# A change to a kernel

A Trainium2 kernel in raw Bass. Each change is traced through the code before it is run; then its result is given, and at the end why.

## The inputs

From the reference program:

~~~python
D_MODEL = 1024
BATCH = 1
SEQ = 1024
DEPTH = 2
DEC_BATCH = 8
DEC_SEQ = 8
PAST_LEN = 1024
PAGE_SIZE = 128
N_META = 16
N_MIXERS = 2
N_POOL_LAYERS = (DEPTH + 1) // 2
N_MLA_LAYERS = DEPTH // 2
POOL_WINDOWS = (2, 4, 8, 16)
N_POOL_GROUPS = len(POOL_WINDOWS)
POOL_GROUP = D_MODEL // N_POOL_GROUPS
POOL_STATE = max(POOL_WINDOWS) - 1
N_HEADS = 8
QK_NOPE = 128
QK_ROPE = 64
V_HEAD = 128
Q_LORA = D_MODEL // 2
KV_LORA = D_MODEL // 4
KV_ROW = KV_LORA + QK_ROPE
ROPE_THETA = 10000.0
SOFTMAX_SCALE = (QK_NOPE + QK_ROPE) ** -0.5
Q_BLOCK = 128
D_FF = -(-(8 * D_MODEL) // (3 * 256)) * 256
ALPHA = (2 * DEPTH) ** 0.25
BETA = (8 * DEPTH) ** -0.25
LN_EPS = 1e-5
RMS_EPS = 1e-6
NEG_INF = -1e30
kernel_name = "hybrid_pool_mla_deepnorm_step"
~~~

The reference program's inputs, by name, type and shape:

~~~text
x_prompt: float32 [1, 1024, 1024]
x_sample: float32 [8, 8, 1024]
state_pool_l0: float32 [8, 15, 1024]
cache_mla_l1: float32 [80, 128, 320]
state_pool_l2: float32 [8, 15, 1024]
cache_mla_l3: float32 [80, 128, 320]
page_table: int32 [8, 8]
meta_tokens: float32 [16, 1024]
pool_w: float32 [1, 4, 256, 256]
pool_scale: float32 [1, 1024]
mla_w_dq: float32 [1, 1024, 512]
mla_g_q: float32 [1, 512]
mla_w_uq: float32 [1, 512, 8, 192]
mla_w_dkv: float32 [1, 1024, 320]
mla_g_kv: float32 [1, 256]
mla_w_uk: float32 [1, 256, 8, 128]
mla_w_uv: float32 [1, 256, 8, 128]
mla_w_o: float32 [1, 1024, 1024]
ffn_w_gate: float32 [2, 1024, 2816]
ffn_w_up: float32 [2, 1024, 2816]
ffn_w_down: float32 [2, 2816, 1024]
ln_g: float32 [2, 2, 1024]
ln_b: float32 [2, 2, 1024]
~~~

## The kernel

This version passes the check below. Parts that the changes do not touch are left out, as marked.

~~~python
from contextlib import ExitStack
import concourse.bass as bass
from concourse import mybir
F32 = mybir.dt.float32
F32R = mybir.dt.float32r
BF16 = mybir.dt.bfloat16
I32 = mybir.dt.int32
ALU = mybir.AluOpType
ACT = mybir.ActivationFunctionType
AX_X = mybir.AxisListType.X
AX_XY = mybir.AxisListType.XY
P = 128
D = 1024
DC = D // P
SEQ = 1024
META = 16
NSEQ = 8
NEW = 8
NS = NSEQ * NEW
PAST = 1024
PAGE = 128
NPAGE = PAST // PAGE
KEYS = SEQ + META
TOK = KEYS + NS
NT = 9
# ... lines 26 to 30 left out
H = 8
NOPE = 128
ROPE = 64
HALF = ROPE // 2
VH = 128
QL = 512
QC = QL // P
KVL = 256
KC = KVL // P
ROW = KVL + ROPE
# ... lines 41 to 56 left out
BANKS = 4
SHARE_FIRST = [(1, 1, 0)] * 4 + [(0, 1, 0)] * 3 + [(0, 0, 0)] * 2
SHARE_ODD = [(0, 1, 1), (0, 2, 1), (1, 1, 1), (0, 1, 1), (0, 2, 2), (1, 2, 1), (1, 2, 1), (1, 1, 1), (0, 1, 1)]
# ... lines 60 to 65 stand in the diff
def cols(t):
    return slice(t * P, t * P + rows(t))
def hybrid_trunk(nc, a):
    ctx = ExitStack()
    with ctx:
        BASE = 16512
        def place(name, shape, dt, offset):
            return nc.alloc_sbuf_tensor_at(name, shape, dt, offset=BASE + offset)
        def run_of(start, *specs):
            made, at = [], start
            for name, shape, dt in specs:
                made.append(place(name, shape, dt, at))
                n = 2 if dt == BF16 else 4
                for k in shape[1:]:
                    n *= k
                at += (n + 31) // 32 * 32
            assert at + BASE <= 229368, (specs[-1][0], at)
            return made, at
        def sem(name):
            return ctx.enter_context(nc.semaphore(name))
        (XR, XH, XL, GB, RAWG, RAWD, OT8, IDF, IDB, MASK, MASK8, COS, SIN, BNS, MV, SD, RS, NM, EPS, EPR,
         PTAB), FREE = run_of(
            0,
# ... lines 89 to 95 stand in the diff
            ("EPS", [P, 1], F32), ("EPR", [P, 1], F32), ("PTAB", [1, NSEQ * NPAGE], I32))
        XH_AT = NT * D * 4
        XL_AT = XH_AT + DC * TOK * 4
        (WGH, WGL, WDH, WDL), FFN_H = run_of(
# ... lines 100 to 106 left out
        (PW, PLT, ST, BC, BP, BM, B8, BS, PSC, CST), _ = run_of(
            FFN_H,
            ("PW", [P, NG, 2, GC], F32), ("PLT", [P, 2, DC, P], F32), ("ST", [P, D], F32),
            ("BC", [P, NG, P], F32), ("BP", [P, NG, P], F32), ("BM", [P, NG, P], F32),
            ("B8", [P, NG, TAIL], F32), ("BS", [P, NG, TAIL], F32), ("PSC", [P, NG, GC], F32),
            ("CST", [P, P + NEW], F32))
        (WKH, WKL, WDH2, WDL2), _ = run_of(
            FFN_END, ("WKH", [P, DC, ROW], F32R), ("WKL", [P, DC, ROW], F32R),
            ("WDH2", [P, D], F32R), ("WDL2", [P, D], F32R))
# ... lines 116 to 122 left out
        MT = place("MT", [P, DC, TOK], F32, XH_AT)
# ... lines 124 to 130 left out
        (QLT, QPS), FREE2 = run_of(
            FREE, ("QLT", [P, KC, NSEQ, H, NEW], F32),
            ("QPS", [ROPE, NSEQ, H, NEW], F32))
        (QR, QT1, QT2, QO), _ = run_of(
            FREE2, ("QR", [P, 2, H, 2, HALF], F32),
            ("QT1", [P, H, 2, HALF], F32), ("QT2", [P, H, 2, HALF], F32), ("QO", [P, 2, H, 2, HALF], F32))
        (QTH, KTH, VT, PR, PTS, ORW, WUQ, WUK, WUV, WOP, KRH, KRL, MX, SM, RI), _ = run_of(
            FREE2,
            ("QTH", [P, 2, TOK], F32R), ("KTH", [P, 2, KEYS], F32R), ("VT", [P, NCH, 2, VH], F32),
            ("PR", [P, 2, NCH * P], F32), ("PTS", [P, 2, NCH, P], F32), ("ORW", [P, 2, VH], F32),
# ... lines 141 to 155 stand in the diff
        ps = ctx.enter_context(nc.psum_tensor("ps", [P, 8, 512], F32))
        def start_at_one(eng, *sems):
            for x in sems:
                eng.sem_inc(x, 1)
        def slot(s):
            return (s + 1) % 3
        def bank2(b, r, n=1024):
            return ps[0:r, b:b + 2, :].rearrange("p a b -> p (a b)")[:, 0:n]
        s_in = [sem(f"s_x{t}") for t in range(NT)]
        s_band, s_cst, s_pw, s_cast, s_scaled = sem("s_band"), sem("s_cst"), sem("s_pw"), sem("s_cast"), sem("s_scaled")
        s_pool, s_pla, s_pld, s_pmm = sem("s_pool"), sem("s_pla"), sem("s_pld"), sem("s_pmm")
        s_row = [sem(f"s_row{k}") for k in range(4)]
        s_gb, s_bs, s_mv, s_sd, s_rs, s_xn, s_lp, s_lv, s_xr, s_tr, s_xh, s_xl = [sem(n) for n in (
            "s_gb", "s_bs", "s_mv", "s_sd", "s_rs", "s_xn", "s_lp", "s_lv", "s_xr", "s_tr", "s_xh", "s_xl")]
        s_out, s_eps, s_past_pe, s_past_dve = sem("s_out"), sem("s_eps"), sem("s_past_pe"), sem("s_past_dve")
        s_y = sem("s_y")
        f_raw, f_rawd = [sem(f"f_raw{l}") for l in (0, 1)], [sem(f"f_rawd{l}") for l in (0, 1)]
        f_ghi, f_glo = [sem(f"f_ghi{l}") for l in (0, 1)], [sem(f"f_glo{l}") for l in (0, 1)]
        f_dhi, f_dlo = [sem(f"f_dhi{l}") for l in (0, 1)], [sem(f"f_dlo{l}") for l in (0, 1)]
        f_gmm, f_umm = [sem(f"f_gmm{l}") for l in (0, 1)], [sem(f"f_umm{l}") for l in (0, 1)]
        f_sil, f_hf = [sem(f"f_sil{l}") for l in (0, 1)], [sem(f"f_hf{l}") for l in (0, 1)]
        f_hh, f_hl = [sem(f"f_hh{l}") for l in (0, 1)], [sem(f"f_hl{l}") for l in (0, 1)]
        f_dmm = [sem(f"f_dmm{l}") for l in (0, 1)]
        m_wl, m_whi, m_wlo, m_g = sem("m_wl"), sem("m_whi"), sem("m_wlo"), sem("m_g")
        m_row = [sem("m_row0"), sem("m_row1")]
        m_kmm, m_qmm, m_cp, m_sq, m_sd, m_ri = (sem("m_kmm"), sem("m_qmm"), sem("m_cp"), sem("m_sq"),
                                                sem("m_sd"), sem("m_ri"))
        m_nrm, m_rt, m_ro, m_dup, m_tr, m_eva, m_evd = (sem("m_nrm"), sem("m_rt"), sem("m_ro"), sem("m_dup"),
                                                        sem("m_tr"), sem("m_eva"), sem("m_evd"))
        q_w, q_mm, q_cp, q_rt, q_ro, q_tr, q_ev, q_t8, q_e8 = [sem(n) for n in (
            "q_w", "q_mm", "q_cp", "q_rt", "q_ro", "q_tr", "q_ev", "q_t8", "q_e8")]
        h_w, h_wo = [sem("h_w0"), sem("h_w1")], [sem("h_wo0"), sem("h_wo1")]
        h_fill, h_fa, h_fd, h_qh, h_ql, h_kr, h_init, h_z = [sem(n) for n in (
            "h_fill", "h_fa", "h_fd", "h_qh", "h_ql", "h_kr", "h_init", "h_z")]
        h_s, h_mx, h_ex, h_sm, h_ri, h_t, h_ta, h_td, h_pv, h_oe, h_to, h_te = [sem(n) for n in (
            "h_s", "h_mx", "h_ex", "h_sm", "h_ri", "h_t", "h_ta", "h_td", "h_pv", "h_oe", "h_to",
            "h_te")]
        c_pg, c_nr = [sem(f"c_pg{b}") for b in range(3)], [sem(f"c_nr{b}") for b in range(3)]
        c_tt, c_tm = sem("c_tt"), sem("c_tm")
# ... lines 195 to 202 stand in the diff
        EXTRA = 6
        ORDER = ((7, 8, 6, 0, 5, 1, 4, 2, 3), (0, 7, 8, 6, 3, 5, 1, 4, 2))
        NQ = len(ORDER[0])
        UNITS = [(h, q) for h in range(H) for q in ORDER[h % 2]]
        NU = len(UNITS)
# ... lines 208 to 255 left out
        SIDE = projection(0)
# ... lines 257 to 276 left out
        NSIDE = len(SIDE)
        SIDE_ACT = [f for f, (kind, h, k) in enumerate(SIDE) if kind in "qktl" or (kind, k) == ("v", 1)]
        SIDE_DVE = [f for f, (kind, h, k) in enumerate(SIDE) if kind in "qko" or (kind, k % 2) == ("v", 0)]
# ... lines 280 to 292 left out
        def evacuate_side(eng, copy, f, low):
# ... lines 294 to 297 left out
            eng.wait_ge(h_fill, f + 1)
            if kind in "qk":
                high, low_part = (QTH, QTL) if kind == "q" else (KTH, KTL)
# ... lines 301 to 304 left out
                eng.wait_ge(h_fa, act_sides(f))
# ... lines 306 to 316 left out
            t, half = k // 2, slice(512 * (k % 2), 512 * (k % 2) + 512)
            if h > 0:
                eng.wait_ge(h_fd, dve_sides(SIDE.index(("o", h - 1, k))))
            return eng.tensor_tensor(XR[:, t, half], XR[:, t, half], src, ALU.add)
        def evacuate_probabilities(eng, copy, u, k, g):
            eng.wait_ge(h_t, k + 1)
            if u >= 2:
                eng.wait_ge(h_pv, u - 1)
            return copy(PTS[:, u % 2, g[0]:g[0] + len(g), :],
                        ps[:, 4 + k % 2, 0:len(g) * P].rearrange("p (m n) -> p m n", n=P))
        def evacuate_pages(eng, copy, s, k):
            eng.wait_ge(c_x, 6 * s + k + 1)
# ... lines 329 to 335 stand in the diff
            own = [u for u in range(t + 1) if (u in ln_vector(k)) == (t in ln_vector(k))]
            if t in ln_vector(k):
# ... lines 338 to 346 left out
        def ln_deviation(act, k, t, r, m):
            act.wait_ge(s_mv, NT * k + t + 1)
            act.activation(SD[0:r, m:m + 1], MV[0:r, m, 1:2], ACT.Sqrt, bias=EPS[0:r, :]).then_inc(s_sd, 1)
        def ln_rows(act, k, t, r, m):
            act.wait_ge(s_rs, 2 * (NT * k + t + 1))
            row = XR[0:r, bass.ds(t, 1), :].rearrange("p o n -> p (o n)")
            act.activation(row, row, ACT.Identity, bias=NM[0:r, m:m + 1], scale=RS[0:r, m:m + 1]).then_inc(s_xn, 1)
# ... lines 354 to 375 left out
        def _(sp):
# ... lines 377 to 381 left out
            for t in range(NT - 1):
# ... lines 383 to 386 left out
                                 ).then_inc(s_pw, 16)
                if t == 2:
# ... lines 389 to 395 stand in the diff
                                 ).then_inc(s_cst, 16)
                    sp.dma_start(COS[:], a["c_cos"]).then_inc(s_cst, 16)
                    sp.dma_start(SIN[:], a["c_sin"]).then_inc(s_cst, 16)
            sp.dma_start(PTAB[:], a["page_table"].rearrange("(o s) n -> o (s n)", o=1)).then_inc(c_pt, 16)
            sp.dma_start(a["o_pool_prompt"][0], a["x_prompt"][0, SEQ - STATE:SEQ, :]).then_inc(s_out, 16)
            sp.dma_start(a["o_pool_sample"][:, 0:STATE - NEW, :], a["state_pool_l0"][:, NEW:STATE, :]
                         ).then_inc(s_out, 16)
            sp.dma_start(a["o_pool_sample"][:, STATE - NEW:STATE, :], a["x_sample"]).then_inc(s_out, 16)
# ... lines 404 to 411 left out
            def load_down(l, n):
                sp.dma_start(RAWD[:], a["ffn_w_down"][l][bass.ds(n * P, P), :]).then_inc(f_rawd[l], 16)
# ... lines 414 to 439 left out
            for t in range(NT):
# ... lines 441 to 445 left out
                else:
                    sp.dma_start(a["o_mla_prompt"][0, 0:META, :], KVR[0:META, t % 2, 0:ROW]).then_inc(m_row[t % 2], 16)
                    sp.dma_start(a["o_mla_sample"].rearrange("s t r -> (s t) r"),
                                 KVR[META:TAIL, t % 2, 0:ROW]).then_inc(m_row[t % 2], 16)
            sp.wait_ge(m_kmm, NT)
            def head_weights(h):
                if h >= 2:
                    sp.wait_ge(h_fill, SIDE.index(("l", h - 2, 0)) + 1)
# ... lines 454 to 460 left out
            def output_weights(h):
                if h >= 2:
                    sp.wait_ge(h_fill, SIDE.index(("o", h - 2, 2 * NT - 3)) + 1)
                sp.dma_start(WOP[:, h % 2, :], a["mla_w_o"][0, h * VH:(h + 1) * VH, :]).then_inc(h_wo[h % 2], 16)
# ... lines 465 to 474 left out
            sp.wait_ge(h_pv, NU)
            sp.wait_ge(c_pt, 16)
            def load_sequence(s, b, used=None):
                pages = [sp.value_load(PTAB[0:1, bass.ds(s * NPAGE + k, 1)], min_val=0,
                                       max_val=a["cache_mla_l1"].shape[0] - 1) for k in range(NPAGE)]
                if used is not None:
                    sp.wait_ge(c_pv, 1 + used)
# ... lines 482 to 496 stand in the diff
            ffn_loads(1)
            for t in range(NT):
# ... lines 499 to 508 left out
        def _(pe):
# ... lines 510 to 514 left out
            def passed():
                pe.sem_inc(s_past_pe, 1)
# ... lines 517 to 592 left out
            def down_tile(l, n, even, t):
# ... lines 594 to 598 left out
                for half in (0, 1):
                    ds = slice(half * 512, half * 512 + 512)
# ... lines 601 to 603 left out
            def last_down(l, t):
# ... lines 605 to 608 left out
                for half in (0, 1):
                    ds = slice(half * 512, half * 512 + 512)
# ... lines 611 to 718 left out
            def side(f):
# ... lines 720 to 752 left out
                else:
# ... lines 754 to 756 left out
                    t, half = k // 2, slice(512 * (k % 2), 512 * (k % 2) + 512)
                    ins = pe.matmul(ps[:, b, :], OT[:, s, cols(t)], WOP[:, s, half], start=True, stop=True)
                ins.then_inc(h_fill, 1)
            def score_piece(u, bank, lo, hi):
# ... lines 761 to 764 left out
                ks = slice(lo, hi)
# ... lines 766 to 802 left out
            def values(u):
# ... lines 804 to 814 left out
                ins.then_inc(h_pv, 1)
# ... lines 816 to 838 left out
            out_transpose(NU - 1)
            for f in LAST_SIDE:
                side(f)
            pe.wait_ge(h_fa, len(SIDE_ACT))
# ... lines 843 to 934 stand in the diff
            for h in range(H):
                for c in range(KC):
                    ins = pe.matmul(ps[:, 0, h * NS:(h + 1) * NS], WUVA[:, c, h, :],
                                    OLT[:, c, h].rearrange("p s t -> p (s t)"), start=(c == 0), stop=(c == KC - 1))
            ins.then_inc(c_oo, 1)
            for t in (0, 1):
                ln_transposes(2, t)
            pe.wait_ge(c_ov, 1)
# ... lines 943 to 947 left out
            ins.then_inc(c_wm, 1)
# ... lines 949 to 951 left out
        def _(act):
# ... lines 953 to 1098 left out
            def exponentials(u):
# ... lines 1100 to 1110 left out
                if last:
                    act.activation(PR[0:r, u % 2, n - 256:n], ps[0:r, EXTRA, 0:256], ACT.Exp,
                                   bias=MX[0:r, m, 2:3], accum_out=SM[0:r, m, 1:2]).then_inc(h_ex, 1)
            def output_rows(u):
                m, r = u % (2 * NQ), unit_q(UNITS[u][1])[1]
                act.wait_ge(h_pv, u + 1)
                act.wait_ge(h_ri, u + 1)
                copy(ORW[0:r, u % 2, :], ps[0:r, 3, 0:VH], RI[0:r, m:m + 1]).then_inc(h_oe, 1)
# ... lines 1119 to 1122 left out
            for u in range(NU):
# ... lines 1124 to 1132 left out
                    side_act(f)
                output_rows(u)
                for f in PLAN[u][2]:
# ... lines 1136 to 1190 stand in the diff
            norm_rows([NSEQ - 1], [slot(NSEQ - 1)])
            swiglu(1)
        @block.vector
        def _(dve):
            start_at_one(dve, c_xd, c_tt, c_ot)
# ... lines 1196 to 1198 left out
            def ln_statistics(k, t, r, m):
                if k > 0 or t > 0:
                    dve.wait_ge(s_mv, NT * k + t)
                for half in (0, 1):
                    dve.bn_stats(BNS[0:r, half, :],
                                 XR[0:r, bass.ds(t, 1), 512 * half:512 * half + 512].rearrange("p o n -> p (o n)")
                                 ).then_inc(s_bs, 1)
                dve.wait_ge(s_bs, 2 * (NT * k + t + 1))
                if k == 2 and r == P:
                    dve.sem_inc(s_past_dve, 1)
                dve.bn_aggr(MV[0:r, m, :], BNS[0:r]).then_inc(s_mv, 1)
            def ln_scales(k, t, r, m):
                one = slice(m, m + 1)
                dve.wait_ge(s_sd, NT * k + t + 1)
                dve.reciprocal(RS[0:r, one], SD[0:r, one]).then_inc(s_rs, 1)
                dve.wait_ge(s_rs, 2 * (NT * k + t) + 1)
                dve.tensor_scalar(NM[0:r, one], MV[0:r, m, 0:1], RS[0:r, one], -1.0, ALU.mult, ALU.mult
                                  ).then_inc(s_rs, 1)
            def ln_gain(k, t):
                r = rows(t)
                first = sum(len(ln_vector(j)) for j in range(k)) + ln_vector(k).index(t)
# ... lines 1220 to 1222 left out
                dve.wait_ge(s_lv, 2 * first + 1)
                dve.tensor_tensor(XR[0:r, t, :], XR[0:r, t, :], GB[0:r, 1, :], ALU.add).then_inc(s_lv, 1)
# ... lines 1225 to 1248 left out
            def pool_add(t):
                r = rows(t)
                dve.wait_ge(s_pmm, t + 1)
                dve.scalar_tensor_tensor(XR[0:r, t, :], XR[0:r, t, :], ALPHA, bank2(4, r), ALU.mult,
                                         ALU.add).then_inc(s_row[0], 1)
# ... lines 1254 to 1264 left out
                    pool_rows(t + 1)
                ln_step(0, t, lambda u: dve.wait_ge(s_row[0], u + 1), pool_add)
# ... lines 1267 to 1273 stand in the diff
                hi, lo = (WKH, WKL) if j < 2 else (WQH, WQL)
                dve.tensor_tensor(lo[:, part, :],
                                  RAWG[:].rearrange("p a b c -> p (a b c)")[:, 0:4 * LATENT_W[j][1]].rearrange(
                                      "p (c n) -> p c n", c=4),
                                  hi[:, part, :].bitcast(F32), ALU.subtract).then_inc(m_wlo, 1)
# ... lines 1279 to 1293 left out
            def down_add(l, n, even, t):
                r = rows(t)
                w = (NT * (0 if even else 1) + t) % 2
                for half in (0, 1):
                    ds = slice(half * 512, half * 512 + 512)
                    dve.wait_ge(f_dmm[l], 1 + 2 * NT * n + 2 * t + half + 1)
                    dve.wait_ge(s_row[2 * l + 1], 2 * NT * n + 2 * t + half + 1)
# ... lines 1301 to 1364 left out
            def copy(out, in_, scale=1.0):
                if scale == 1.0:
                    return dve.tensor_copy(out, in_)
                return dve.tensor_scalar(out, in_, scale, None, ALU.mult)
# ... lines 1369 to 1420 left out
            output_columns(NU - 1)
            for f in LAST_SIDE:
                side_dve(f)
# ... lines 1424 to 1431 stand in the diff
                dve.wait_ge(c_ex, 1 + 2 * s + 2)
# ... lines 1433 to 1472 stand in the diff
            ln_scales(2, NSEQ - 1, P, slot(NSEQ - 1))
            dve.wait_ge(c_oo, 1)
            dve.tensor_copy(OT8[:, :, META:TAIL], ps[:, 0, :].rearrange("p (h n) -> p h n", h=H)).then_inc(c_ov, 1)
            dve.wait_ge(c_wm, 1)
# ... lines 1477 to 1488 left out
        def _(pool):
            def ln_pool(k, tiles=range(NT)):
                own = [t for t in range(NT) if t not in ln_vector(k)]
                before = sum(NT - len(ln_vector(j)) for j in range(k))
                pool.wait_ge(s_gb, 32 * (k + 1))
                for n, t in enumerate(own):
                    if t not in tiles:
                        continue
                    row = XR[0:rows(t), t, :]
                    pool.wait_ge(s_xn, NT * k + t + 1)
                    pool.tensor_tensor(row, row, GB[0:rows(t), 0, :], ALU.mult).then_inc(s_lp, 1)
                    pool.wait_ge(s_lp, 2 * (before + n) + 1)
                    pool.tensor_tensor(row, row, GB[0:rows(t), 1, :], ALU.add).then_inc(s_lp, 1)
# ... lines 1502 to 1539 left out
            for t in range(NT):
                r = rows(t)
                pool.wait_ge(m_ro, 2 * t + 2)
                pool.tensor_copy(KVR[0:r, t % 2, ROW:ROW + ROPE], KVR[0:r, t % 2, KVL:ROW]).then_inc(m_dup, 1)
            def rope_queries(h, half):
# ... lines 1545 to 1547 left out
                pool.wait_ge(h_qh, 2 * h + half)
                pool.tensor_copy(QRS[ROPE * half:ROPE * half + ROPE, h % 2, :], QPT[at:at + ROPE, h // 2, :]
                                 ).then_inc(h_qh, 1)
            def rope_queries_low(h):
                at = ROPE * (h % 2)
                pool.wait_ge(h_qh, 2 * (h + 1))
                pool.tensor_tensor(QRS[at:at + ROPE, h % 2, :], QPT[at:at + ROPE, h // 2, :],
                                   QRS[at:at + ROPE, h % 2, :].bitcast(F32), ALU.subtract).then_inc(h_ql, 1)
# ... lines 1556 to 1560 left out
            pool.wait_ge(h_fill, 1)
# ... lines 1562 to 1565 left out
            for u in range(NU):
# ... lines 1567 to 1571 left out
                if h < H and step in ROPE_AFTER[:2]:
                    pool.wait_ge(h_z, u + 1)
                    rope_queries(h, ROPE_AFTER.index(step))
                    pool.wait_ge(h_qh, 2 * h + ROPE_AFTER.index(step) + 1)
                if h < H and step == ROPE_AFTER[2]:
# ... lines 1577 to 1583 stand in the diff
_IN = ["x_prompt", "x_sample", "state_pool_l0", "cache_mla_l1", "page_table", "meta_tokens", "pool_w", "pool_scale",
       "mla_w_dq", "mla_g_q", "mla_w_uq", "mla_w_dkv", "mla_g_kv", "mla_w_uk", "mla_w_uv", "mla_w_o", "ffn_w_gate",
       "ffn_w_up", "ffn_w_down", "ln_g", "ln_b"]
_OUT = [("o_y_prompt", (1, SEQ, D)), ("o_y_sample", (NSEQ, NEW, D)), ("o_pool_prompt", (1, STATE, D)),
        ("o_pool_sample", (NSEQ, STATE, D)), ("o_mla_prompt", (1, KEYS, ROW)), ("o_mla_sample", (NSEQ, NEW, ROW))]
def shape_constants():
# ... lines 1590 to 1594 left out
    for g, w in enumerate(WINDOWS):
# ... lines 1596 to 1602 left out
        for s in range(NSEQ):
            for t in range(NEW):
                col = META + s * NEW + t
                for e in range(STATE + t - w + 1, STATE + t + 1):
                    if e < STATE:
                        state[s * STATE + e, g, col] = f(1) / f(w)
                    else:
                        tail[META + s * NEW + e - STATE, g, col] = f(1) / f(w)
                tail[col, g, col] -= 1
    pos = np.zeros((P, NT), f)
    for t in range(NT - 1):
        pos[:, t] = META + t * P + np.arange(P)
    pos[0:META, NT - 1] = np.arange(META)
# ... lines 1616 to 1622 stand in the diff
        "c_mask_new": np.where(key > tok, f(-1e30), f(0)).astype(f),
        "c_cos": np.cos(ang).astype(f), "c_sin": np.sin(ang).astype(f),
    }
def kernel(**inputs):
    import numpy as np
# ... lines 1628 to 1640 left out
~~~

## The check

Each version is built for the chip and then run in the instruction-level simulator with its race detector on. The run must end, and the outputs must be finite and agree with the reference within bounds. A version can fail by a data race, a semaphore race, a deadlock, NaN or inf, wrong values, a read of memory that it has not written, or a refusal by the build. The simulator fills memory that was never written with NaN and refuses most reads of bytes that still belong to an earlier tile.

## Change 1, to the kernel above

~~~diff
--- before.py
+++ after.py
@@ -60,6 +60,7 @@
 SHARE_EVEN = [(0, 2, 1)] + [(1, 1, 1)] * 8
 SHARE_LAST = [(0, 0, 0)] + [(0, 1, 1)] * 8
 ROPE_AFTER = (2, 4, 6)
+POOL_TILES = ((0,), (), (), (1,), (2,), (3,), (4, 5, 6, 7))
 LATENT_W = (("mla_w_dkv", ROW), ("mla_w_dkv", ROW), ("mla_w_dq", QL), ("mla_w_dq", QL))
 def rows(t):
     return P if t < NT - 1 else TAIL
@@ -89,7 +90,7 @@
             ("XR", [P, NT, D], F32), ("XH", [P, DC, TOK], F32R), ("XL", [P, DC, TOK], F32R),
             ("GB", [P, 2, D], F32),
             ("RAWG", [P, 2, DC, P], F32), ("RAWD", [P, D], F32), ("OT8", [P, H, TAIL], F32),
-            ("IDF", [P, P], F32), ("IDB", [P, P], BF16), ("MASK", [P, P], BF16), ("MASK8", [NS, NEW], BF16),
+            ("IDF", [P, P], F32), ("IDB", [P, P], BF16), ("MASK", [P, P], BF16), ("MASK8", [P, NEW], BF16),
             ("COS", [P, NT, HALF], F32), ("SIN", [P, NT, HALF], F32),
             ("BNS", [P, 2, 6], F32), ("MV", [P, NT, 2], F32), ("SD", [P, NT], F32), ("RS", [P, NT], F32),
             ("NM", [P, NT], F32),
@@ -141,15 +142,20 @@
             ("WUQ", [P, 2, QC, NOPE], F32), ("WUK", [P, KC, 2, NOPE], F32), ("WUV", [P, KC, 2, VH], F32),
             ("WOP", [P, 2, D], F32), ("KRH", [P, KEYS], F32R), ("KRL", [P, KEYS], F32R),
             ("MX", [P, 18, 3], F32), ("SM", [P, 18, 3], F32), ("RI", [P, 18], F32))
-        (CR, NR, CT, CPT, PS, PST, OS, OLT, QLS, QPQ, KNEW, SMX, SSM, SRI, WUVA), _ = run_of(
+        (CR, NR, NRH, CH, PS, OS, OLT, QLS, QPQ, KNEW, SMX, SSM, SRI), _ = run_of(
             FREE2,
-            ("CR", [P, 3, NPAGE, ROW], F32), ("NR", [NEW, 3, KVL], F32),
-            ("CT", [P, KC, PAST], F32), ("CPT", [ROPE, PAST], F32),
-            ("PS", [NS, PAST + NEW], F32), ("PST", [P, NPAGE + 1, NS], F32), ("OS", [NS, KVL], F32),
+            ("CR", [P, 3, NPAGE, ROW], F32), ("NR", [P, 3, KVL], F32), ("NRH", [P, 2, KVL], F32R),
+            ("CH", [P, 2, NPAGE, KVL], F32R), ("PS", [P, (NPAGE + 1) * P], F32), ("OS", [P, KVL], F32),
             ("OLT", [P, KC, H, NSEQ, NEW], F32),
-            ("QLS", [P, 3, KC, NS], F32), ("QPQ", [ROPE, 3, NS], F32), ("KNEW", [P, 3, KC + 1, NEW], F32),
-            ("SMX", [NS, 3, 3], F32), ("SSM", [NS, 3, 3], F32), ("SRI", [NS, 3], F32),
-            ("WUVA", [P, KC, H, VH], F32))
+            ("QLS", [P, 3, KC, 2 * NS], F32), ("QPQ", [P, 3, 2 * NS], F32), ("KNEW", [P, KC + 1, NS], F32),
+            ("SMX", [P, 3, 3], F32), ("SSM", [P, 3, 3], F32), ("SRI", [P, 3], F32))
+        CRL = place("CRL", [P, 3, NPAGE, ROW], F32R, FREE2)
+        NRL = place("NRL", [P, 3, KVL], F32R, FREE2 + 3 * NPAGE * ROW * 4)
+        (CT, CPT, PST), ROOM = run_of(
+            XH_AT, ("CT", [P, KC, PAST], F32), ("CPT", [P, PAST], F32), ("PST", [P, NPAGE + 1, 2 * NS], F32R))
+        assert ROOM <= XH_AT + QC * TOK * 4
+        WUVA = place("WUVA", [P, KC, H, VH], F32, XH_AT + QC * TOK * 4)
+        IIF = place("IIF", [P, NS], F32, XH_AT + QC * TOK * 4 + KC * H * VH * 4)
         assert FREE + 2 * 2 * DC * P * 4 <= FREE2 + NPAGE * ROW * 4
         WOA = place("WOA", [P, H, D], F32, XL_AT)
         WQPE = RAWG[:].rearrange("p a b c -> p (a b c)").rearrange("p (c h e) -> p c h e", c=QC, h=H)
@@ -195,8 +201,8 @@
         c_pt, c_w, c_wo, c_qs, c_x, c_xa, c_xd, c_s, c_mx, c_ex, c_sm, c_ri = [sem(n) for n in (
             "c_pt", "c_w", "c_wo", "c_qs", "c_x", "c_xa", "c_xd", "c_s", "c_mx",
             "c_ex", "c_sm", "c_ri")]
-        c_t, c_pv, c_oe, c_to, c_ot, c_ov, c_oo, c_wm = [sem(n) for n in (
-            "c_t", "c_pv", "c_oe", "c_to", "c_ot", "c_ov", "c_oo", "c_wm")]
+        c_t, c_pv, c_oe, c_to, c_ot, c_ov, c_oo, c_wm, c_z, c_nh, c_nl, c_kn, c_ii = [sem(n) for n in (
+            "c_t", "c_pv", "c_oe", "c_to", "c_ot", "c_ov", "c_oo", "c_wm", "c_z", "c_nh", "c_nl", "c_kn", "c_ii")]
         def load_gain_bias(sp, k):
             sp.dma_start(GB[:, 0, :], a["ln_g"][k // 2, k % 2, :].partition_broadcast(P)).then_inc(s_gb, 16)
             sp.dma_start(GB[:, 1, :], a["ln_b"][k // 2, k % 2, :].partition_broadcast(P)).then_inc(s_gb, 16)
@@ -329,7 +335,7 @@
             c, ks = k % 3, slice(512 * (k // 3), 512 * (k // 3) + 512)
             if c < 2:
                 return copy(CT[:, c, ks], ps[:, k % 2, :])
-            return copy(CPT[:, ks], ps[0:ROPE, k % 2, :])
+            return copy(CPT[:, ks], ps[:, k % 2, :])
         def ln_vector(k):
             return LN_VECTOR[k]
         def wait_normed(eng, k, t):
@@ -389,7 +395,7 @@
                     load_gain_bias(sp, 0)
                     sp.dma_start(IDF[:], a["c_ident"]).then_inc(s_cst, 16)
                     sp.dma_start(CST[:, 0:P], a["c_mask"]).then_inc(s_cst, 16)
-                    sp.dma_start(CST[0:NS, P:P + NEW], a["c_mask_new"]).then_inc(s_cst, 16)
+                    sp.dma_start(CST[:, P:P + NEW], a["c_mask_new"]).then_inc(s_cst, 16)
                     sp.dma_start(B8[0:TAIL], a["c_band_tail"]).then_inc(s_cst, 16)
                     sp.dma_start(BS[0:NSEQ * STATE], a["c_band_state"]).then_inc(s_cst, 16)
                     sp.dma_start(ST[0:NSEQ * STATE], a["state_pool_l0"].rearrange("s r d -> (s r) d")
@@ -482,15 +488,17 @@
                 for k, page in enumerate(pages):
                     sp.dma_start(CR[:, b, k, :], a["cache_mla_l1"][bass.ds(page, 1)].rearrange("o r n -> (o r) n")
                                  ).then_inc(c_pg[b], 16)
-                sp.dma_start(NR[:, b, :], a["o_mla_sample"][bass.ds(s, 1), :, 0:KVL].rearrange("o t r -> (o t) r")
+                if s == 0:
+                    sp.wait_ge(c_z, 4)
+                sp.dma_start(NR[0:NEW, b, :], a["o_mla_sample"][s, :, 0:KVL]
                              ).then_inc(c_nr[b], 16)
             for s in (0, 1):
                 load_sequence(s, slot(s))
             sp.wait_ge(h_fill, NSIDE)
             load_gain_bias(sp, 2)
-            with sp.Fori(0, 2) as j:
-                for k in (2, 3, 4):
-                    load_sequence(3 * j + k, slot(k), 3 * j + k - 2)
+            for s in range(2, NSEQ):
+                load_sequence(s, slot(s), s - 2)
+            sp.wait_ge(c_kn, 1)
             sp.dma_start(WUVA.rearrange("p c h v -> p c (h v)"),
                          a["mla_w_uv"][0].rearrange("(c p) h v -> p c (h v)", p=P)).then_inc(c_w, 16)
             sp.dma_start(WOA[:], a["mla_w_o"][0].rearrange("(h v) n -> v h n", v=VH)).then_inc(c_wo, 16)
@@ -843,92 +851,89 @@
             pe.wait_ge(h_fd, len(SIDE_DVE))
             def page_unit(s, k, b):
                 c, half = k % 3, k // 3
+                first = c * P if c < KC else ROW - P
                 pe.wait_ge(c_xa if k % 2 == 0 else c_xd, 1 + 3 * s + k // 2)
-                if c == 2:
-                    passed()
-                w = P if c < 2 else ROPE
                 for m in range(4):
-                    ins = pe.transpose(ps[0:w, k % 2, m * P:(m + 1) * P],
-                                       CR[:, b, 4 * half + m, c * P:c * P + w], IDF[:])
+                    ins = pe.transpose(ps[:, k % 2, m * P:(m + 1) * P],
+                                       CR[:, b, 4 * half + m, first:first + P], IDF[:])
                 ins.then_inc(c_x, 1)
             def sample_scores(s, half, b):
                 ks = slice(512 * half, 512 * half + 512)
                 if half == 0:
                     pe.wait_ge(c_xa, 1 + 3 * s + 2)
                     pe.wait_ge(c_xd, 1 + 3 * s + 1)
-                    pe.wait_ge(c_qs, 3 * s + 3)
+                    pe.wait_ge(c_qs, 2 * s + 2)
                     pe.wait_ge(c_ex, 1 + 2 * s)
                 else:
                     pe.wait_ge(c_xa, 1 + 3 * s + 3)
                     pe.wait_ge(c_xd, 1 + 3 * s + 3)
                 for c in range(KC):
-                    pe.matmul(ps[0:NS, 2 + half, :], QLS[:, b, c, :], CT[:, c, ks], start=(c == 0), stop=False)
-                pe.matmul(ps[0:NS, 2 + half, :], QPQ[:, b, :], CPT[:, ks], start=False, stop=True)
+                    pe.matmul(ps[:, 2 + half, :], QLS[:, b, c, :], CT[:, c, ks], start=(c == 0), stop=False)
+                pe.matmul(ps[:, 2 + half, :], QPQ[:, b, :], CPT[:, ks], start=False, stop=True)
                 if half == 1:
+                    new = slice(s * NEW, s * NEW + NEW)
+                    if s == 0:
+                        pe.wait_ge(c_kn, 1)
                     for c in range(KC):
-                        pe.matmul(ps[0:NS, 4, 0:NEW], QLS[:, b, c, :], KNEW[:, b, c, :], start=(c == 0), stop=False)
-                    pe.matmul(ps[0:NS, 4, 0:NEW], QPQ[:, b, :], KNEW[0:ROPE, b, KC, :], start=False, stop=False)
-                    pe.matmul(ps[0:NS, 4, 0:NEW], IDB[0:NS, 0:NS], MASK8[:], start=False, stop=True
-                              ).then_inc(c_s, 1)
+                        pe.matmul(ps[:, 7, 0:NEW], QLS[:, b, c, :], KNEW[:, c, new], start=(c == 0), stop=False)
+                    pe.matmul(ps[:, 7, 0:NEW], QPQ[:, b, :], KNEW[:, KC, new], start=False, stop=False)
+                    pe.matmul(ps[:, 7, 0:NEW], IDB[:], MASK8[:], start=False, stop=True).then_inc(c_s, 1)
             def probability_transposes(s):
                 pe.wait_ge(c_ex, 1 + 2 * s + 2)
-                pe.wait_ge(c_tm, 1 + s)
+                pe.wait_ge(c_tt, 1 + 2 * s)
                 pe.wait_ge(c_ot, 1 + s)
-                passed()
                 for k in range(NPAGE):
-                    pe.transpose(ps[:, 5, k * NS:(k + 1) * NS], PS[:, k * P:(k + 1) * P], IDF[0:NS, 0:NS])
-                pe.transpose(ps[0:NEW, 7, 2 * NS:3 * NS], PS[:, PAST:PAST + NEW], IDF[0:NS, 0:NS]).then_inc(c_t, 1)
-            def sample_outputs(s, b, turn, between=None):
-                pe.wait_ge(c_tm, 1 + s + 1)
-                pe.wait_ge(c_tt, 1 + s + 1)
-                pe.wait_ge(c_nr[b], 16 * turn)
+                    pe.transpose(ps[:, 4 + k // 4, k % 4 * P:(k % 4 + 1) * P], PS[:, k * P:(k + 1) * P], IDF[:])
+                pe.transpose(ps[:, 6, 3 * P:4 * P], PS[:, PAST:PAST + P], IDF[:]).then_inc(c_t, 1)
+            def sample_outputs(s, b, between=None):
+                pe.wait_ge(c_tt, 1 + 2 * s + 2)
                 pe.wait_ge(c_oe, 1 + s)
-                for k in range(NPAGE):
-                    pe.matmul(ps[0:NS, 6, 0:KVL], PST[:, k, :], CR[:, b, k, 0:KVL], start=(k == 0), stop=False)
+                for k in range(NPAGE + 1):
+                    if k in (0, NPAGE // 2, NPAGE):
+                        pe.wait_ge(c_nl, 3 * s + 2 * k // NPAGE + 1)
+                    high = CH[:, s % 2, k, :] if k < NPAGE else NRH[:, s % 2, :]
+                    low = CRL[:, b, k, 0:KVL] if k < NPAGE else NRL[:, b, :]
+                    pe.matmul(ps[:, 6, 0:KVL], PST[:, k, :], high, start=(k == 0), stop=False)
+                    ins = pe.matmul(ps[:, 6, 0:KVL], PST[:, k, :], low, start=False, stop=(k == NPAGE))
                     if between is not None and k in (1, 4):
                         between(3 + k // 3)
-                pe.matmul(ps[0:NS, 6, 0:KVL], PST[0:NEW, NPAGE, :], NR[:, b, :], start=False, stop=True
-                          ).then_inc(c_pv, 1)
+                ins.then_inc(c_pv, 1)
             def sample_out_transposes(s):
                 pe.wait_ge(c_oe, 1 + s + 1)
-                pe.wait_ge(c_ot, 1 + s)
-                passed()
+                if s == 0:
+                    pe.wait_ge(c_ii, 1)
                 for c in range(KC):
-                    ins = pe.transpose(ps[:, 7, c * NS:(c + 1) * NS], OS[:, c * P:(c + 1) * P], IDF[0:NS, 0:NS])
+                    ins = pe.matmul(ps[:, 6, KVL + c * NS:KVL + (c + 1) * NS], OS[:, c * P:(c + 1) * P], IIF[:],
+                                    start=True, stop=True)
                 ins.then_inc(c_to, 1)
-            def buffer_turn(j, k):
-                return j + 1 + (k - slot(k) + 1) // 3 if slot(k) else j + (k + 1) // 3
-            def sample_step(j, k):
-                s = 3 * j + k
-                first = isinstance(s, int) and s == 0
-                sample_scores(s, 1, slot(k))
-                if not first:
+            def buffer_turn(s):
+                return s // 3 + 1 if slot(s) else (s + 1) // 3
+            def sample_step(s):
+                sample_scores(s, 1, slot(s))
+                if s > 0:
                     probability_transposes(s - 1)
-                pe.wait_ge(c_pg[slot(k + 1)], 16 * NPAGE * buffer_turn(j, k + 1))
+                pe.wait_ge(c_pg[slot(s + 1)], 16 * NPAGE * buffer_turn(s + 1))
                 for unit in (0, 1, 2):
-                    page_unit(s + 1, unit, slot(k + 1))
-                if first:
+                    page_unit(s + 1, unit, slot(s + 1))
+                if s == 0:
                     for unit in (3, 4):
                         page_unit(1, unit, slot(1))
                 else:
-                    sample_outputs(s - 1, slot(k + 2), buffer_turn(j, k - 1),
-                                   lambda unit: page_unit(s + 1, unit, slot(k + 1)))
-                page_unit(s + 1, 5, slot(k + 1))
-                sample_scores(s + 1, 0, slot(k + 1))
-                if not first:
+                    sample_outputs(s - 1, slot(s - 1), lambda unit: page_unit(s + 1, unit, slot(s + 1)))
+                page_unit(s + 1, 5, slot(s + 1))
+                sample_scores(s + 1, 0, slot(s + 1))
+                if s > 0:
                     sample_out_transposes(s - 1)
             pe.wait_ge(c_pg[slot(0)], 16 * NPAGE)
             for unit in range(6):
                 page_unit(0, unit, slot(0))
             sample_scores(0, 0, slot(0))
-            sample_step(0, 0)
-            with pe.Fori(0, 2) as j:
-                for k in (1, 2, 3):
-                    sample_step(j, k)
+            for s in range(NSEQ - 1):
+                sample_step(s)
             sample_scores(NSEQ - 1, 1, slot(NSEQ - 1))
             for s in (NSEQ - 2, NSEQ - 1):
                 probability_transposes(s)
-                sample_outputs(s, slot(s), buffer_turn(0, s))
+                sample_outputs(s, slot(s))
                 sample_out_transposes(s)
             pe.wait_ge(c_ot, 1 + NSEQ)
             pe.wait_ge(c_w, 16)
@@ -1136,55 +1141,74 @@
                     side_act(f)
             act.wait_ge(h_fill, NSIDE)
             def sample_queries(s, b):
-                act.wait_ge(h_fa, len(SIDE_ACT))
-                act.wait_ge(h_fd, len(SIDE_DVE))
-                copy(QLS[:, b], QLT[:, :, bass.ds(s, 1)].rearrange("p c o h t -> p c (o h t)")).then_inc(c_qs, 1)
-                copy(KNEW[:, b], MT[:, 4:7, bass.ds(KEYS + s * NEW, NEW)]).then_inc(c_qs, 1)
-                copy(QPQ[:, b, :], QPS[:, bass.ds(s, 1)].rearrange("p o h t -> p (o h t)")).then_inc(c_qs, 1)
+                if s == 0:
+                    act.wait_ge(c_z, 4)
+                copy(QLS[:, b].rearrange("p c (a n) -> p c a n", a=2),
+                     QLT[:, :, s].rearrange("p c h t -> p c (h t)").rearrange("p c (a n) -> p c a n", a=1
+                     ).to_broadcast([P, KC, 2, NS])).then_inc(c_qs, 1)
+                copy(QPQ[ROPE:P, b, :].rearrange("p (a n) -> p a n", a=2),
+                     QPS[:, s].rearrange("p h t -> p (h t)").rearrange("p (a n) -> p a n", a=1
+                     ).to_broadcast([ROPE, 2, NS])).then_inc(c_qs, 1)
+            def latents_high(s, half, b):
+                if half == 0:
+                    act.wait_ge(c_pg[b], 16 * NPAGE * (s // 3 + 1 if b else (s + 1) // 3))
+                    if s >= 2:
+                        act.wait_ge(c_pv, s)
+                ks = slice(4 * half, 4 * half + 4)
+                copy(CH[:, s % 2, ks, :], CR[:, b, ks, 0:KVL]).then_inc(c_nh, 1)
+                if half == 1:
+                    act.wait_ge(c_nr[b], 16 * (s // 3 + 1 if b else (s + 1) // 3))
+                    copy(NRH[0:NEW, s % 2, :], NR[0:NEW, b, :]).then_inc(c_nh, 1)
             def sample_probabilities(s, b):
                 act.wait_ge(c_mx, 3 * s + 3)
-                act.activation(PS[:, 0:PAST], bank2(2, NS), ACT.Exp, bias=SMX[:, b, 2:3],
+                act.activation(PS[:, 0:PAST], bank2(2, P), ACT.Exp, bias=SMX[:, b, 2:3],
                                accum_out=SSM[:, b, 0:1]).then_inc(c_ex, 1)
-                act.activation(PS[:, PAST:PAST + NEW], ps[0:NS, 4, 0:NEW], ACT.Exp, bias=SMX[:, b, 2:3],
+                act.activation(PS[:, PAST:PAST + NEW], ps[:, 7, 0:NEW], ACT.Exp, bias=SMX[:, b, 2:3],
                                accum_out=SSM[:, b, 1:2]).then_inc(c_ex, 1)
             def transposed_probabilities(s):
                 act.wait_ge(c_t, s + 1)
-                copy(PST[:, 0:NPAGE, :].rearrange("p k n -> p (k n)"), ps[:, 5, :]).then_inc(c_tm, 1)
+                copy(PST[:, 0:NPAGE, 0:NS], ps[:, 4:6, :].rearrange("p a (k n) -> p (a k) n", n=P)[:, :, 0:NS]
+                     ).then_inc(c_tm, 1)
+                copy(PST[:, NPAGE, 0:NS], ps[:, 6, 3 * P:3 * P + NS]).then_inc(c_tm, 1)
             def sample_rows(s, b):
                 act.wait_ge(c_pv, 1 + s + 1)
                 act.wait_ge(c_ri, s + 1)
-                copy(OS[:], ps[0:NS, 6, 0:KVL], SRI[:, b:b + 1]).then_inc(c_oe, 1)
-            def sample_step(j, k):
-                s = 3 * j + k
-                first = isinstance(s, int) and s == 0
-                if not first:
-                    sample_queries(s + 1, slot(k + 1))
+                copy(OS[:], ps[:, 6, 0:KVL], SRI[:, b:b + 1]).then_inc(c_oe, 1)
+            def sample_step(s):
+                if s > 0:
+                    sample_queries(s + 1, slot(s + 1))
                     transposed_probabilities(s - 1)
                 evacuate_pages(act, copy, s + 1, 0).then_inc(c_xa, 1)
                 evacuate_pages(act, copy, s + 1, 2).then_inc(c_xa, 1)
-                sample_probabilities(s, slot(k))
+                latents_high(s, 0, slot(s))
+                sample_probabilities(s, slot(s))
                 evacuate_pages(act, copy, s + 1, 4).then_inc(c_xa, 1)
-                if not first:
-                    sample_rows(s - 1, slot(k - 1))
-                if k % 3 == 0:
-                    norm_rows([0] if first else [s - 2, s - 1, s], [slot(n) for n in ([0] if first else (1, 2, 3))])
+                if s > 0:
+                    sample_rows(s - 1, slot(s - 1))
+                latents_high(s, 1, slot(s))
+                if s % 3 == 0:
+                    norm_rows([0] if s == 0 else [s - 2, s - 1, s],
+                              [slot(n) for n in ([0] if s == 0 else (1, 2, 3))])
             def norm_rows(tiles, columns):
                 for t, m in zip(tiles, columns):
                     ln_deviation(act, 2, t, P, m)
                 for t, m in zip(tiles, columns):
                     ln_rows(act, 2, t, P, m)
+            act.wait_ge(h_fa, len(SIDE_ACT))
+            act.wait_ge(h_fd, len(SIDE_DVE))
+            copy(KNEW[:], MT[:, 4:7, KEYS:TOK]).then_inc(c_kn, 1)
             for k in (0, 2, 4):
                 evacuate_pages(act, copy, 0, k).then_inc(c_xa, 1)
             for s in (0, 1):
                 sample_queries(s, slot(s))
-            sample_step(0, 0)
-            with act.Fori(0, 2) as j:
-                for k in (1, 2, 3):
-                    sample_step(j, k)
+            for s in range(NSEQ - 1):
+                sample_step(s)
             for s in (NSEQ - 2, NSEQ - 1):
                 transposed_probabilities(s)
                 if s == NSEQ - 2:
+                    latents_high(NSEQ - 1, 0, slot(NSEQ - 1))
                     sample_probabilities(NSEQ - 1, slot(NSEQ - 1))
+                    latents_high(NSEQ - 1, 1, slot(NSEQ - 1))
                 sample_rows(s, slot(s))
                 if s == NSEQ - 2:
                     split_gate_up(1, 0)
@@ -1267,7 +1291,7 @@
             dve.wait_ge(s_cst, 16 * 8)
             dve.tensor_copy(IDB[:], IDF[:]).then_inc(s_cast, 1)
             dve.tensor_copy(MASK[:], CST[:, 0:P]).then_inc(s_cast, 1)
-            dve.tensor_copy(MASK8[:], CST[0:NS, P:P + NEW]).then_inc(s_cast, 1)
+            dve.tensor_copy(MASK8[:], CST[:, P:P + NEW]).then_inc(s_cast, 1)
             def latent_low(j):
                 dve.wait_ge(m_whi, j + 1)
                 part = slice(4 * (j % 2), 4 * (j % 2) + 4)
@@ -1424,8 +1448,8 @@
             dve.wait_ge(h_fill, NSIDE)
             def sample_maxima(s, b):
                 dve.wait_ge(c_s, s + 1)
-                dve.reduce_max(SMX[:, b, 0:1], bank2(2, NS), AX_X, negate=True).then_inc(c_mx, 1)
-                dve.reduce_max(SMX[:, b, 1:2], ps[0:NS, 4, 0:NEW], AX_X, negate=True).then_inc(c_mx, 1)
+                dve.reduce_max(SMX[:, b, 0:1], bank2(2, P), AX_X, negate=True).then_inc(c_mx, 1)
+                dve.reduce_max(SMX[:, b, 1:2], ps[:, 7, 0:NEW], AX_X, negate=True).then_inc(c_mx, 1)
                 dve.wait_ge(c_mx, 3 * s + 2)
                 dve.tensor_tensor(SMX[:, b, 2:3], SMX[:, b, 0:1], SMX[:, b, 1:2], ALU.min).then_inc(c_mx, 1)
             def sample_sums(s, b):
@@ -1433,40 +1457,43 @@
                 dve.tensor_tensor(SSM[:, b, 2:3], SSM[:, b, 0:1], SSM[:, b, 1:2], ALU.add).then_inc(c_sm, 1)
                 dve.wait_ge(c_sm, s + 1)
                 dve.reciprocal(SRI[:, b:b + 1], SSM[:, b, 2:3]).then_inc(c_ri, 1)
-            def new_probabilities(s):
-                dve.wait_ge(c_t, s + 1)
-                dve.tensor_copy(PST[0:NEW, NPAGE, :], ps[0:NEW, 7, 2 * NS:3 * NS]).then_inc(c_tt, 1)
+            def probabilities_low(s):
+                dve.wait_ge(c_tm, 1 + 2 * s + 1)
+                dve.tensor_tensor(PST[:, 0:NPAGE, NS:2 * NS],
+                                  ps[:, 4:6, :].rearrange("p a (k n) -> p (a k) n", n=P)[:, :, 0:NS],
+                                  PST[:, 0:NPAGE, 0:NS].bitcast(F32), ALU.subtract).then_inc(c_tt, 1)
+                dve.wait_ge(c_tm, 1 + 2 * s + 2)
+                dve.tensor_tensor(PST[:, NPAGE, NS:2 * NS], ps[:, 6, 3 * P:3 * P + NS],
+                                  PST[:, NPAGE, 0:NS].bitcast(F32), ALU.subtract).then_inc(c_tt, 1)
             def sample_columns(s):
                 dve.wait_ge(c_to, s + 1)
-                dve.tensor_copy(OLT[:, :, :, bass.ds(s, 1), :].rearrange("p c h o t -> p (c h) (o t)"),
-                                ps[:, 7, 0:KC * NS].rearrange("p (c t) -> p c t", t=NEW)).then_inc(c_ot, 1)
-            def sample_step(j, k):
-                s = 3 * j + k
-                first = isinstance(s, int) and s == 0
-                if not first:
-                    new_probabilities(s - 1)
+                dve.tensor_copy(OLT[:, :, :, s, :].rearrange("p c h t -> p (c h) t"),
+                                ps[:, 6, KVL:KVL + KC * NS].rearrange("p (c t) -> p c t", t=NEW)).then_inc(c_ot, 1)
+            def sample_step(s):
+                if s > 0:
+                    probabilities_low(s - 1)
                 evacuate_pages(dve, copy, s + 1, 1).then_inc(c_xd, 1)
-                sample_maxima(s, slot(k))
+                sample_maxima(s, slot(s))
                 evacuate_pages(dve, copy, s + 1, 3).then_inc(c_xd, 1)
-                sample_sums(s, slot(k))
+                sample_sums(s, slot(s))
                 evacuate_pages(dve, copy, s + 1, 5).then_inc(c_xd, 1)
-                ln_statistics(2, s, P, slot(k))
-                if not first:
+                ln_statistics(2, s, P, slot(s))
+                if s > 0:
                     sample_columns(s - 1)
-                if k % 3 == 0:
-                    for n in (range(1) if first else range(1, 4)):
-                        ln_scales(2, s - k + n, P, slot(n))
+                if s % 3 == 0:
+                    for t in ([0] if s == 0 else (s - 2, s - 1, s)):
+                        ln_scales(2, t, P, slot(t))
+            dve.wait_ge(c_kn, 1)
+            dve.tensor_tensor(IIF[:], IDF[:, 0:NS], IDF[:, NS:2 * NS], ALU.add).then_inc(c_ii, 1)
             dve.wait_ge(h_fd, len(SIDE_DVE))
             for k in (1, 3, 5):
                 evacuate_pages(dve, copy, 0, k).then_inc(c_xd, 1)
-            sample_step(0, 0)
-            with dve.Fori(0, 2) as j:
-                for k in (1, 2, 3):
-                    sample_step(j, k)
+            for s in range(NSEQ - 1):
+                sample_step(s)
             sample_maxima(NSEQ - 1, slot(NSEQ - 1))
             ln_statistics(2, NSEQ - 1, P, slot(NSEQ - 1))
             for s in (NSEQ - 2, NSEQ - 1):
-                new_probabilities(s)
+                probabilities_low(s)
                 if s == NSEQ - 2:
                     sample_sums(NSEQ - 1, slot(NSEQ - 1))
                 sample_columns(s)
@@ -1577,7 +1604,26 @@
                     pool.wait_ge(h_z, u + 1)
                     rope_queries_low(h)
                     pool.wait_ge(h_ql, h + 1)
-            ln_pool(2, range(NT - 1))
+            def latents_low(s, b):
+                pool.wait_ge(c_x, 6 * (s + 1))
+                for half in (0, 1):
+                    ks = slice(4 * half, 4 * half + 4)
+                    pool.wait_ge(c_nh, 3 * s + half + 1)
+                    pool.tensor_tensor(CRL[:, b, ks, 0:KVL], CR[:, b, ks, 0:KVL], CH[:, s % 2, ks, :].bitcast(F32),
+                                       ALU.subtract).then_inc(c_nl, 1)
+                pool.wait_ge(c_nh, 3 * s + 3)
+                pool.tensor_tensor(NRL[0:NEW, b, :], NR[0:NEW, b, :], NRH[0:NEW, s % 2, :].bitcast(F32),
+                                   ALU.subtract).then_inc(c_nl, 1)
+            pool.wait_ge(h_fill, NSIDE)
+            pool.wait_ge(h_pv, NU)
+            pool.memset(NR[:], 0.0).then_inc(c_z, 1)
+            pool.memset(NRH[:].bitcast(F32), 0.0).then_inc(c_z, 1)
+            pool.memset(PS[:, PAST:PAST + P], 0.0).then_inc(c_z, 1)
+            pool.memset(QPQ[:], 0.0).then_inc(c_z, 1)
+            for s in range(NSEQ):
+                latents_low(s, slot(s))
+                if s > 0:
+                    ln_pool(2, POOL_TILES[s - 1])
             gate_up_low(1, 0)
             ln_pool(2, (NT - 1,))
             swiglu(1)
@@ -1616,7 +1662,7 @@
     pos[META:TAIL, NT - 1] = PAST + np.arange(NS) % NEW
     freq = (f(10000.0) ** (-np.arange(0, ROPE, 2, dtype=f) / f(ROPE))).astype(f)
     ang = (pos[:, :, None] * freq[None, None, :]).astype(f)
-    tok, key = np.arange(NS)[:, None] % NEW, np.arange(NEW)[None, :]
+    tok, key = np.arange(P)[:, None] % NEW, np.arange(NEW)[None, :]
     return {
         "c_band_cur": cur, "c_band_prev": prev, "c_band_meta": meta, "c_band_tail": tail, "c_band_state": state,
         "c_ident": np.eye(P, dtype=f), "c_mask": np.where(j > i, f(-1e30), f(0)).astype(f),
~~~

### Trace

1. Hunks in order.
- `POOL_TILES` is new, with seven tuples. `MASK8` grows from NS to P rows.
- The FREE2 run is relaid. `CRL` and `NRL` alias `CR` and `NR`. `CT`, `CPT`, `PST` and `WUVA` move into the XH bytes, and the new `IIF` is placed there.
- Semaphores c_z, c_nh, c_nl, c_kn and c_ii are new. `CPT` is evacuated on 128 rows. `c_mask_new` has 128 rows.
- SP: `NR` loads take eight rows and wait c_z; the loops are unrolled; `WUVA` waits c_kn.
- PE: operands have 128 rows, new scores use bank 7, transposed probabilities use banks 4 to 6, outputs use high and low products, and `passed()` calls go.
- ACT: queries are duplicated and `latents_high` is added. DVE: `probabilities_low` and `IIF` are added. Pool: `latents_low`, four memsets and interleaved `ln_pool` are added.

2. Space and aliases. TOK = 1104, so one MT chunk is 4416 bytes and QC chunks are 17664. CT 8192 + CPT 4096 + PST 4608 = 16896, under the assert. WUVA covers 17664 to 25856 and IIF 25856 to 26112, inside XH's 35328. `NR` follows CR's 3·8·320·4 = 30720 bytes, exactly `NRL`'s offset. The FREE2 run comes to about 67 KB, below the old run of about 68 KB. The space closes.

3. Are MT bytes overwritten too early? MT chunks 0 to 3 serve the head projections, finished at h_fill = NSIDE. ACT waits h_fa and h_fd before writing CT. DVE waits c_kn, raised after those waits. IIF and WUVA both follow c_kn, so the `KNEW` copy from MT[4:7] is complete. In the other direction, `ln_transposes(2, t)` stands after the WUVA matmuls on PE, and matmuls complete in program order. An XH evacuation waiting on those transposes therefore follows every CT, PST, IIF and WUVA read. The evacuation lines are left out.

4. Is any padded operand unwritten? Pool zeroes all of NR, NRH, QPQ and PS[:, 1024:1152] after `pool.wait_ge(h_fill, NSIDE)` and h_pv. PE's last read of the old FREE2 bytes precedes that. ACT's exponentials and QPQ copies follow `act.wait_ge(c_z, 4)`; SP's first NR load does too. NRL rows 8 to 127 share NR's zero bytes. PS columns 1032 to 1151 stay zero, so PST's page-8 rows 8 and up are zero against zero NRH and NRL rows.

5. Is the rope half lined up? `first = ROW - P` = 192, so CPT rows 0..63 hold latent columns 192..255 and rows 64..127 hold rope. QPQ rows 0..63 are zero and rows 64..127 are copied from QPS. KNEW chunk KC is MT[6], whose upper half is the duplicate made by `KVR[0:r, t % 2, ROW:ROW + ROPE]`; its transposition is in left-out lines, though the old copy already read all 128 rows. Values agree.

6. Arithmetic. Score rows 64..127 repeat rows 0..63; mask row p uses p % 8, matching h·8+t. PST columns 0..63 are the high part and 64..127 the remainder. Both multiply CH plus CRL. Then OS.T times IIF, with IIF[p,n] = 1 at p = n and p = n+64, adds the halves. The row scale SRI is duplicated in the same way. The result is the full product.

7. CR buffer cycle. slot(0)=1, slot(1)=2, slot(2)=0, slot(3)=1. For s=3 SP waits c_pv ≥ 2, which is sequence 0's output given the starting 1 used by the other waits. That output waits c_nl 1, 2, 3, each behind c_nh 1, 2, 3. Thus ACT's and Pool's reads have ended. Pool's in-place write waits c_x ≥ 6(s+1), after all page transposes of s. For s=7, SP waits c_pv ≥ 6, sequence 4, the former slot-2 user. The c_pg turns for s=0..7 are 1,1,1,2,2,2,3,3; c_nr has the same turns. A later turn's increments are issued only after ACT's and PE's waits, so they cannot meet an earlier wait.

8. CH and NRH have two buffers. At s=2 ACT waits c_pv ≥ 2, sequence 0; at s=7, c_pv ≥ 7, sequence 5. Right.

9. Does a PSUM bank collide? The Trainium skill's page on PSUM says any two engines in one bank and quadrant at once is an error, whatever the addresses. Bank 6 holds outputs 0:256, output columns 256:384 and the tail 384:512. `probability_transposes(s)` waits c_ot 1+s (DVE done) and follows the previous out-transposes, which waited c_oe. `sample_outputs(s)` waits c_tt 1+2s+2, which DVE gives after c_tm 1+2s+2, so both readers are done. `sample_out_transposes` waits c_oe 1+s+1. DVE reads banks 4 and 5 only after ACT's first copy while ACT reads bank 6, then reads bank 6 after the second. Bank 7 is rewritten after c_ex 1+2s and read by DVE, then by ACT behind c_mx. No pair overlaps.

10. PST is rewritten after c_t of s, which PE issues behind outputs s-1. PS is rewritten after `transposed_probabilities(s-1)`. OS is rewritten after c_pv of s, behind the previous out-transposes. QLS slot reuse follows page evacuations whose transposes stand behind the old scores.

11. Could a cycle form? ACT step 0: evacuations, high half 0, exponentials, high half 1, norm tile 0. Pool then does latents_low(0), latents_low(1), tile 0. A middle trip, s=4: Pool waits tile 1's s_xn, raised at the end of ACT step 3, which needs only outputs of 2 and hence c_nl up to 9, already given. Tiles 2 and 3 come from the same step. After latents_low(7), tiles 4..6 come from step 6, while tile 7 needs outputs 7, whose c_nl = 24 precedes it. In the tail, ACT's high half of 7 waits c_pv ≥ 7, given in PE step 6. PE's outputs 6 need c_nl = 21 only. DVE's sums of 7 need ACT's exponentials, whose maxima were issued earlier. No cycle. SP's c_z wait needs the remaining `o` sides, whose WOP loads were issued before.

12. Early layer-1 weights: the retained assert, 16384 ≤ 6144 + 10240, confines the first pair to QLT, QPS and CR slot 0. Its last user is sequence 5, finished before ACT's `split_gate_up(1, 0)` behind rows 6. The FFN placement itself is left out.

13. Operand rules. Subtractions use one PSUM input on DVE and none on Pool; IIF's inputs share quadrants. PST, CH, CRL, NRH and NRL are all F32R. Zero padding is written as F32 through NR and a bitcast; the Trainium skill does not say whether a build objects to that. The removed `passed()` calls only raise s_past_pe; no printed line waits on it. The broadcast copies use at most three free dimensions.

14. Weighing: no printed line yields a fault. The riskiest new access is Pool's in-place `CRL` write over `CR`, closed by `pool.wait_ge(c_x, 6 * (s + 1))` and the c_nh wait. What remains is the builder's view of F32-written zeros read as F32R, and the left-out placements. The forecast is that it passes.

Verdict before the run: it passes the check (chance of passing: 79 in 100).

### Result

The version read memory that it had not written, or went out of bounds.

~~~text
RuntimeError: Attempt to read data for sbuf tensor NRL_145 (id: 102) accessed memory that's potentially conflicting with
  - NR_132 (line 74, 
~~~

## Trying a fix

The message, cut after `NR_132 (line 74,`, refuses a read through NRL_145 because its bytes still belong to NR_132, the tensor at the same address. `pool.memset(NR[:], 0.0)` writes all 128 rows through `NR`. `latents_low` then writes only `NRL[0:NEW, b, :]`, eight rows. The last low product in `sample_outputs` reads `NRL[:, b, :]`, so rows 8 to 127 were last written under the other name. Equal bytes do not suffice; the `NR` memset added by the change sets this off. A repair must write the padding through `NRL`. The memset is the place, because `NR` itself is read only in rows 0 to 7, after its load. `CRL` is read only where `latents_low` wrote it, and `NRH`, `PS` and `QPQ` are zeroed under their own names.

~~~diff
--- before.py
+++ after.py
@@ -1617,5 +1617,5 @@
             pool.wait_ge(h_fill, NSIDE)
             pool.wait_ge(h_pv, NU)
-            pool.memset(NR[:], 0.0).then_inc(c_z, 1)
+            pool.memset(NRL[:].bitcast(F32), 0.0).then_inc(c_z, 1)
             pool.memset(NRH[:].bitcast(F32), 0.0).then_inc(c_z, 1)
             pool.memset(PS[:, PAST:PAST + P], 0.0).then_inc(c_z, 1)
~~~

Rows 8 to 127 of `NRL` now belong to it from the start, and no later line writes them before PE's last read of `NRL`. Rows 0 to 7 go to `NR` with each load, which still waits for c_z, and return to `NRL` in the Pool subtraction before PE reads. Sizes and counts stay. The bitcast memset has the form already used for `NRH`. The risk is ownership tracked more coarsely than by written bytes, or a later fault behind this first stop; passing is likelier. Chance of passing: 80 in 100.

The patched version passed the check.

The run confirms that zeroing through `NRL` removes the refusal and that no other fault hid behind it; the patched version was not run on a chip. The patch only quiets the check: the same bytes get the same zeros in the same order, and nothing is given up. The try says that a repair must write the padding through `NRL`. That is too strict: reading only the eight written rows, `PST[0:NEW, NPAGE, :]` against `NRL[0:NEW, b, :]`, would also avoid reading the padding through `NRL`; that version was not run.

## Why change 1 failed

The deciding rule is the check's own: most reads of bytes that still belong to an earlier tile are refused. It goes by the name of the last write, not by the value. Before the change the new latents had one name in this phase: `NR` was `[NEW, 3, KVL]`, its load filled all eight rows, and the matmul paired it with `PST[0:NEW, NPAGE, :]`, so no padding was read.

By the code's addresses only the checker objects: the zeros and the wait chain through `c_nl` and `c_z` are the same either way.

The trace in hindsight. Step 4 went wrong: "NRL rows 8 to 127 share NR's zero bytes." It proved that the bytes hold zeros and took that as a valid write for `NRL`. It never asked under which name they were written, though the check says that most reads of bytes belonging to an earlier tile are refused.

Steps 13 and 14 came near the spot but doubted the dtype of the zeros. The patched version still writes zeros through an F32 bitcast, so that doubt was misplaced. Step 14's "no printed line yields a fault" is false: `NRL[:, b, :]` in `sample_outputs` is read over rows that only `pool.memset(NR[:], 0.0)` had written. The step also ranked `CRL` over `CR` as the riskiest access, but `CRL` is written in every column that PE reads, and `NRL` is not written in every row that PE reads.

To carry over. When a change lays a second tensor name over the same bytes, check for each read, padded rows included, that every byte it takes was last written under the name being read; for most reads, zeros written under the other name do not satisfy this checker.
